# Transformer block with several attention branches and product-key experts

A Trainium2 kernel in Tile, and a series of changes to it. Each change is traced through the code, then its result is given.

Activations lie with features on the partitions, eight tiles of 512 tokens; `fetch` loads a weight block by DMA, splits it into a high and a low part, and `mm3` sums three matmuls per block in PSUM. In the expert layer `route` finds each token's experts with VectorE, `gate_set` and `products` turn them into gate matrices with TensorE, and these go to the DRAM tensor `Gd`. The first 128 tokens gather expert rows through GpSimd in `sparse`; the other 384 run densely over 128 expert blocks, some computed early by `ahead` and parked in `stash`. The last loops load gates and early results, weigh them and accumulate `down` over all blocks. Semaphores and slots are assigned from tile accesses, and `manual_schedule` holds the named engines to program order.

## The inputs

The reference program's inputs, by name, type and shape:

~~~text
x: float32 [1, 512, 1024]
mem: float32 [1, 256, 1024]
g_norm: float32 [1, 6, 1024]
g_mem: float32 [1, 1024]
w_in: float32 [1, 1024, 5376]
attn_sinks: float32 [1, 8]
w_spatial: float32 [1, 4, 128, 128]
b_spatial: float32 [1, 4, 128]
g_sgu: float32 [1, 512]
w_pool: float32 [1, 4, 128, 128]
pool_scale: float32 [1, 512]
w_branch: float32 [1, 3, 512, 1024]
w_out: float32 [1, 1024, 1024]
w_q_mem: float32 [1, 1024, 512]
w_kv_mem: float32 [1, 1024, 1024]
w_o_mem: float32 [1, 512, 1024]
w_up: float32 [1, 1024, 4096]
w_down: float32 [1, 4096, 1024]
c_2: float32 [1, 1024]
positions_2: int32 [1, 512]
w_ada_2: float32 [1024, 6144]
b_ada_2: float32 [6144]
norm1_g_2: float32 [1024]
w_in_2: float32 [1024, 2216]
mla_qa_g_2: float32 [384]
mla_kva_g_2: float32 [256]
w_uq_2: float32 [384, 768]
w_ukv_2: float32 [256, 1024]
mla_q_g_2: float32 [96]
mla_k_g_2: float32 [96]
fox_q_g_2: float32 [64]
fox_k_g_2: float32 [64]
b_f_2: float32 [8]
w_o_2: float32 [1024, 1024]
norm2_g_2: float32 [1024]
w_pq_2: float32 [1024, 2048]
sub_keys_2: float32 [8, 2, 128, 128]
peer_u_2: float32 [16384, 1024]
peer_v_2: float32 [16384, 1024]
~~~

## The kernel

This version passes the check below. Parts that the changes do not touch are left out, as marked.

~~~python
import math
from contextlib import ExitStack
import numpy as np
import concourse.bass as bass
import concourse.tile as tile
from concourse import mybir
from concourse._compat import with_exitstack
import concourse._compat as _compat
def _warn_once_fixed(msg, *args, **kwargs):
    kwargs.pop("level", None)
    pass
_compat.warn_once_per_call_stack = _warn_once_fixed
_compat.log.warn_once_per_call_stack = _warn_once_fixed
try:
    import concourse.bass as _b
    _b.log.warn_once_per_call_stack = _warn_once_fixed
except Exception:
    pass
FT = mybir.dt.float32
FR = mybir.dt.float32r
BF = mybir.dt.bfloat16
F16 = mybir.dt.float16
I32 = mybir.dt.int32
U32 = mybir.dt.uint32
AF = mybir.ActivationFunctionType
OP = mybir.AluOpType
AX = mybir.AxisListType
PSUM = bass.MemoryType.PSUM
DRAM = bass.MemoryType.DRAM
S = 512
D = 1024
KT = 8
EPS = 1e-6
NEG = -1e30
P_LAYOUT = [
# ... lines 36 to 44 left out
P_N = _n
C_LAYOUT = [
# ... lines 47 to 54 left out
C_N = _n
# ... lines 56 to 58 left out
    def put(name, a):
        a = np.asarray(a, f)
        c[:, C_COL[name]:C_COL[name] + a.shape[1]] = a
# ... lines 62 to 80 left out
def pack_fm(w, tiles):
    k = w.shape[0] // 128
    cols = np.concatenate(tiles)
    a = w[:, cols].reshape(k, 128, len(tiles), 128)
    return np.ascontiguousarray(a.transpose(2, 1, 0, 3))
def rng_tiles(lo, hi):
    return [np.arange(i, i + 128) for i in range(lo, hi, 128)]
def col(v):
    return np.asarray(v).reshape(-1, 128).T
# ... lines 90 to 144 left out
    def put(name, b):
        b = np.asarray(b)
        b = b.reshape(128, -1)
        p[:, P_COL[name]:P_COL[name] + b.shape[1]] = b
# ... lines 149 to 177 left out
def tile_kernel(ctx, tc, I, out):
    nc = tc.nc
    V, A, G, T = nc.vector, nc.scalar, nc.gpsimd, nc.tensor
    per = ctx.enter_context(tc.tile_pool(name="per", bufs=1))
    dram = ctx.enter_context(tc.tile_pool(name="dram", bufs=1, space=DRAM))
# ... lines 183 to 185 left out
    def open_psum(**bufs):
        st = ExitStack()
        pl.psum = st.enter_context(tc.tile_pool(name="psum", bufs=1, space=PSUM, reuse_waits="tile"))
        pl.banks = bufs
        return st
    def ps(name, tag, shape=(128, 512)):
        return pl.psum.tile(list(shape), FT, name=name, tag=tag, bufs=pl.banks[tag])
    x = per.tile([128, KT, S], FT, name="x")
    prm = per.tile([128, P_N], FT, name="prm")
    cst = per.tile([128, C_N], FT, name="cst")
    nc.sync.dma_start(x[:, 0], I["xT"][:, 0])
    nc.sync.dma_start(prm, I["params"])
    def P(name, j=0, n=1):
        return prm[:, P_COL[name] + j:P_COL[name] + j + n]
    def C(name, j=0, n=1):
        return cst[:, C_COL[name] + j:C_COL[name] + j + n]
    ident = C("ident", 0, 128)
    one = C("one")
    def g(name, dt=FT, shape=(128, 512)):
        return pl.g.tile(list(shape), dt, name=name, tag="g")
    def small(name, n, dt=FT):
        if n <= 8:
            return pl.sm.tile([128, n], dt, name=name, tag="s", bufs=40)
        return pl.sm.tile([128, n], dt, name=name, tag="sb", bufs=6)
    def split(h, l, src, scale=None, eng=None):
        if scale is None:
            A.activation(h, src, AF.Copy)
            (eng or V).tensor_tensor(l, src, h.bitcast(FT), op=OP.subtract)
        else:
            A.activation(h, src, AF.Copy, scale=scale)
            V.scalar_tensor_tensor(l, src, scale, h.bitcast(FT), op0=OP.mult, op1=OP.subtract)
    fillers = []
    pl.fill = .34
    count = [0]
    def fetch(ap, n=1024, eng=None):
        r = pl.w.tile([128, 1024], FT, name="wr", tag="wr", bufs=pl.nr)
        nc.sync.dma_start(r[:, :n], ap)
        h = pl.w.tile([128, 1024], FR, name="wh", tag="wh", bufs=pl.nh)
        l = pl.w.tile([128, 1024], FR, name="wl", tag="wl", bufs=pl.nh)
        split(h[:, :n], l[:, :n], r[:, :n], eng=eng)
        count[0] += pl.fill
        if fillers and count[0] > .999:
            count[0] -= 1
            fillers.pop(0)()
        return h[:, :n], l[:, :n]
    events, clock = [], [0]
    def tick():
        clock[0] += 1
        while events and events[0][0] <= clock[0]:
            events.pop(0)[1]()
    def at_times(times, steps):
        events.extend([(clock[0] + after, f) for after, f in zip(times, steps)])
        events.sort(key=lambda e: e[0])
    def settle(done=None, c=None):
        while events and (done is None or c.start not in done):
            events.pop(0)[1]()
    def mm3(o, pairs, first=True, last=True):
        n = len(pairs)
        for j, ((wh, wl), (xh, xl)) in enumerate(pairs):
            T.matmul(o, wh, xh, start=first and j == 0, stop=False)
            T.matmul(o, wh, xl, start=False, stop=False)
            T.matmul(o, wl, xh, start=False, stop=last and j == n - 1)
            tick()
    def linear(w, X, tag="mm"):
        h, l = w if isinstance(w, tuple) else fetch(w, len(X) * 128)
        h = h.rearrange("p (k c) -> p k c", c=128)
        l = l.rearrange("p (k c) -> p k c", c=128)
        o = ps("acc", tag)
        mm3(o, [((h[:, j], l[:, j]), X[j]) for j in range(len(X))])
        return o
    def linear2(w, X):
        k = len(X)
        h, l = w if isinstance(w, tuple) else fetch(w, 2 * k * 128)
        h = h.rearrange("p (m k c) -> p m k c", m=2, k=k)
        l = l.rearrange("p (m k c) -> p m k c", m=2, k=k)
        for a in range(2):
            o = ps("acc", "mm")
            mm3(o, [((h[:, a, j], l[:, a, j]), X[j]) for j in range(k)])
            yield o
    def ss_cols(o, sq, rhs):
        for t in range(sq.shape[-1] // 128):
            T.matmul(o[:, t], sq[:, t * 128:(t + 1) * 128], rhs, start=True, stop=True)
    def rsqrt_mean(dst, src, n, inv):
        v = small("vv", n)
        V.tensor_scalar(v, src, inv, EPS, op0=OP.mult, op1=OP.add)
        G.tensor_tensor(dst, v, mhalf[:, :n], op=OP.pow)
    def turned(o, src, rows=0):
        T.transpose(o, src, ident[rows:, rows:])
    def ss_turned(dst, o, sq, w):
        for t in range(sq.shape[-1] // 128):
            turned(o[:, t * 128:(t + 1) * 128], sq[:, t * 128:(t + 1) * 128])
        V.tensor_reduce(dst, o[:, :sq.shape[-1]].rearrange("p (c n) -> p c n", n=w), axis=AX.X, op=OP.add)
    def bcast(r, name, tag="tp", nt=4):
        o = ps(name, tag)
        for t in range(nt):
            turned(o[:, t * 128:(t + 1) * 128], r[:, t:t + 1].to_broadcast([128, 128]))
        return o
# ... lines 283 to 294 left out
    class SumSq:
        def __init__(self, width=512, tag="sq"):
            self.acc, self.width, self.tag = None, width, tag
        def add(self, src):
            if self.width == 256:
                q = pl.bd.tile([128, 256], FT, name="sq", tag=self.tag, bufs=3)
# ... lines 301 to 308 left out
    pl.sm = st1.enter_context(tc.tile_pool(name="small", bufs=1))
    pl.w = st1.enter_context(tc.tile_pool(name="weights", bufs=1))
    pl.nr, pl.nh = 3, 4
    stg1 = ExitStack()
    pl.bd = stg1.enter_context(tc.tile_pool(name="boundary", bufs=1))
    pl.g = stg1.enter_context(tc.tile_pool(name="generic", bufs=32))
    sta = ExitStack()
    adp = sta.enter_context(tc.tile_pool(name="ada", bufs=1))
    st_ps = open_psum(mm=4, sc=2, tp=2)
    ada = {}
    def ada_unit(c, k):
        def run():
            r = pl.w.tile([128, 1024], FT, name="wr", tag="wr", bufs=pl.nr)
            nc.sync.dma_start(r, I["w_ada"][k * 128:(k + 1) * 128, c * 1024:(c + 1) * 1024])
            if k == 0:
                ada[c] = adp.tile([128, 1024], FT, name="adaacc", tag="adaacc", bufs=1)
# ... lines 325 to 333 left out
    ALL = slice(0, 512)
    pl.tag2 = "tp"
    HALVES = (slice(0, 256), slice(256, 512))
    def run(rests):
        f = rests.pop(0)
        if f:
            f()
    class Gained:
        def __init__(self, j0):
            self.j0, self.X, self.R, self.ss, self.done = j0, [], None, {}, set()
# ... lines 344 to 354 left out
            def rest():
                V.scalar_tensor_tensor(l[:, c], x[:, k, c], gain, h[:, c].bitcast(FT), op0=OP.mult, op1=OP.subtract)
            return rest
        def sums(self, c=ALL):
            self.r = token_rstd(self.ss[c.start].acc, D, nt=(c.stop - c.start) // 128, name="nr", tag=pl.tag2)
        def finish(self, c=ALL):
            n = (c.stop - c.start) // 128
            rp = bcast(self.r, "nrb", nt=n, tag=pl.tag2)
            if self.R is None:
                self.R = g("R")
            V.tensor_copy(self.R[:, c], rp[:, :n * 128])
            return self.R
    class Collect:
        def __init__(self, j0, c=ALL):
            self.j0, self.c, self.n = j0, c, c.stop - c.start
            self.ys, self.ss = {}, SumSq(self.n)
        def take(self, m, o, keep):
            self.ss.add(o)
            A.activation(keep, o, AF.Copy, scale=P("g_norm", self.j0 + m))
            self.ys[m] = keep
        def sums(self):
            self.r = token_rstd(self.ss.acc, D, nt=self.n // 128, name="pr")
        def finish(self, then):
            rp = bcast(self.r, "prb", nt=self.n // 128)[:, :self.n]
            rests = []
            for k in range(KT):
# ... lines 381 to 384 left out
                if len(rests) > (self.n == 256):
                    run(rests)
            while rests:
                run(rests)
    def there_and_back(w, first=()):
        held = list(first)
        for m in range(KT):
            if m >= len(held):
                held.append(fetch(w[m]))
            yield HALVES[0], m, held[m]
        for m in range(KT - 1, -1, -1):
            yield HALVES[1], m, held[m] if m >= KT - 4 else fetch(w[m])
    def part(X, c):
        return [(h[:, c], l[:, c]) for h, l in X]
    def norms(times, y, n, c):
        def start(f, *a):
            return lambda: f(*a)
        steps = [start(n.sums, c), start(n.finish, c)]
        if y is not None:
            steps = [y.sums, start(y.finish, n.take)] + steps
        at_times(times, steps)
    def linears_halved(ws_, n):
# ... lines 407 to 415 left out
        return os_
    w_first = [fetch(I["w_in"][m]) for m in (10,)]
    for k in range(1, KT):
        nc.sync.dma_start(x[:, k], I["xT"][:, k])
        if k == 2:
            w_first.append(fetch(I["w_in"][11]))
    nc.sync.dma_start(cst, I["consts"])
    w_first += [fetch(I["w_in"][m]) for m in (12, 13)]
    n0 = Gained(0)
    for k in range(KT):
        n0.take(k)()
    X = n0.X
    identr = per.tile([128, 128], FR, name="identr")
    V.tensor_copy(identr, ident)
    identb = per.tile([128, 128], BF, name="identb")
    V.tensor_copy(identb, ident)
    maskw = per.tile([128, 256], BF, name="maskw")
    G.memset(maskw, 0.0)
    G.memset(maskw[0:64, 192:256], NEG)
    G.memset(maskw[64:128, 0:64], NEG)
    maskc = per.tile([128, 128], BF, name="maskc")
    io = per.tile([128, 128], FT, name="io")
    G.iota(io, pattern=[[1, 128]], base=0, channel_multiplier=-1, allow_small_or_imprecise_dtypes=True)
    V.tensor_scalar(maskc, io, 0.0, NEG, op0=OP.is_gt, op1=OP.mult)
    mhalf = per.tile([128, 64], FT, name="mhalf")
    G.memset(mhalf, -0.5)
    mod = per.tile([128, 48], FT, name="mod")
    silc = per.tile([128, 8], FT, name="silc")
    first_p = [linear(w, X) for w in w_first[:1]]
    n0.sums()
    R = n0.finish()
    first_p += [linear(w, X) for w in w_first[1:]]
    st2 = ExitStack()
    br = st2.enter_context(tc.tile_pool(name="branches", bufs=1))
    def proj_in(m):
        return linear(I["w_in"][m], X)
    def branch_tiles():
        h = br.tile([128, 4, 512], FR, name="bh", tag="bh", bufs=2)
        l = br.tile([128, 4, 512], FR, name="bl", tag="bl", bufs=2)
        return h, l
# ... lines 456 to 459 left out
    bs = g("bs").rearrange("p (g i) -> p g i", g=4)
    nc.sync.dma_start(bs, bass.AP(tensor=I["b_s"].tensor, offset=I["b_s"].offset, ap=[[0, 128], [128, 4], [1, 128]]))
    gs = g("gs")
    nc.sync.dma_start(gs, bass.AP(tensor=I["g_sgu"].tensor, offset=I["g_sgu"].offset, ap=[[0, 128], [1, 512]]))
    def gelu_in(o):
        z = g("suz")
        V.tensor_tensor(z, o, R, op=OP.mult)
        A.activation(z, z, AF.Gelu_apprx_tanh)
        return z
# ... lines 469 to 572 left out
    NG = 8
# ... lines 574 to 576 left out
    def gate(j):
        if j >= len(order):
            return
        n, m = order[j]
        o = proj_in(18 + n * 8 + m)
        t = br.tile([128, 512], FT, name="gate", tag="gate", bufs=NG)
        V.tensor_tensor(t, o, R, op=OP.mult)
        A.activation(t, t, AF.Tanh, scale=0.5)
        gate_of[n, m] = t
# ... lines 586 to 605 left out
    for gi, w in enumerate((2, 4, 8, 16)):
        o = proj_in(14 + gi)
        c = br.tile([128, 528], FT, name="pc", tag="pc", bufs=2)
# ... lines 609 to 612 left out
        while step < w:
            lo += step
            b = br.tile([128, 528], FT, name="pb", tag="pb", bufs=2)
# ... lines 616 to 628 left out
    M = []
# ... lines 630 to 645 left out
    mp_ = st2.enter_context(tc.tile_pool(name="mem", bufs=1, reuse_waits="tile"))
    mem = mp_.tile([128, KT, 256], FT, name="mem")
    nc.sync.dma_start(mem, I["memT"])
    MX = []
    mh = mp_.tile([128, KT, 256], FR, name="mh_")
    ml = mp_.tile([128, KT, 256], FR, name="ml_")
# ... lines 652 to 656 left out
    Rm = mp_.tile([128, 256], FT, name="Rm")
    rms = []
    def mem_norm():
        rms.append(token_rstd(mss.acc, D, nt=2, name="nmr"))
        rm_p = bcast(rms[0], "nmb", nt=2)
        V.tensor_copy(Rm, rm_p[:, :256])
    mk = mp_.tile([128, 4, 256], FT, name="mk")
    mv = mp_.tile([128, 2, 512], FT, name="mv")
# ... lines 665 to 690 left out
    X = n2.X
    sc_m = 1.0 / math.sqrt(128)
    OM = []
    qms, pms = {}, {}
    def mem_query(hd):
        o = linear(I["w_q_mem"][hd], X)
        qms[hd] = g("qm")
        settle()
        V.tensor_tensor(qms[hd], o, n2.R, op=OP.mult)
    def mem_scores(hd):
        p = pms[hd] = mp_.tile([128, 4, 256], FT, name="pm", tag="pm", bufs=2)
# ... lines 702 to 766 left out
    X, R = n4.X, n4.R
# ... lines 768 to 770 left out
    tab = st3.enter_context(tc.tile_pool(name="tables", bufs=1, reuse_waits="tile", side="right"))
    st2 = ExitStack()
    ff = st2.enter_context(tc.tile_pool(name="ffn", bufs=1, reuse_waits="tile"))
    yacc = ff.tile([128, KT, 512], FT, name="yacc")
    MAGIC = 12582912.0
# ... lines 776 to 794 left out
    def table(sn, cs, a, b, sgn, more, name):
# ... lines 796 to 801 left out
        t = tab.tile([128, 512], FT, name=name, tag=name)
# ... lines 803 to 816 left out
    for gr in range(4):
        U = []
        for m in range(8):
# ... lines 820 to 824 left out
            h = ff.tile([128, 512], FR, name="uh", tag="uh", bufs=10)
            l = ff.tile([128, 512], FR, name="ul", tag="ul", bufs=10)
# ... lines 827 to 841 left out
    class Modulated:
        def __init__(self, gname, sh, scl):
            self.g1 = small("g1", 8)
            self.sh = sh
            V.scalar_tensor_tensor(self.g1, mod[:, scl * 8:scl * 8 + 8], 1.0, P(gname, 0, 8), op0=OP.add, op1=OP.mult)
            self.X, self.ss, self.done = [], {}, set()
        def take(self, k, c=ALL):
            if c.start not in self.ss:
                self.ss[c.start] = SumSq(c.stop - c.start, "sq2")
            self.ss[c.start].add(x[:, k, c])
        def sums(self, c=ALL):
            self.r = token_rstd(self.ss[c.start].acc, D, nt=(c.stop - c.start) // 128, name="mr", tag=pl.tag2)
        def finish(self, c=ALL):
# ... lines 855 to 857 left out
            for k in range(KT):
                if len(self.X) == k:
                    self.X.append(pl.X())
                t = pl.bd.tile([128, 256], FT, name="mt", tag="mt", bufs=3)
# ... lines 862 to 872 left out
    def fetch_u(ap):
        r = pl.w.tile([128, 1024], FT, name="wr", tag="wr", bufs=pl.nr)
        nc.sync.dma_start(r, ap)
        parts = []
        for c in (slice(0, 512), slice(512, 1024)):
            h, l = (ff.tile([128, 512], FR, name=n, tag=n, bufs=10) for n in ("uh", "ul"))
            split(h, l, r[:, c])
            parts.append((h, l))
        return parts
# ... lines 882 to 899 left out
    X = m1.X
# ... lines 901 to 903 left out
    at = st2.enter_context(tc.tile_pool(name="attn", bufs=1, reuse_waits="tile"))
    x1 = dram.tile([128, KT, S], FT, name="x1")
    nc.sync.dma_start(x1, x)
    fq, fk = [x[:, m] for m in range(4)], [x[:, 4 + m] for m in range(4)]
    rf = at.tile([128, 64], FT, name="rf", tag="rf")
    vfox = at.tile([128, 4, 512], FT, name="vfox")
    sums = []
    def fox_sums():
        m, s = sums.pop(0)
        fp_ = ps("fss", "tp")
        v = small("fss_", 8)
        ss_turned(v, fp_, s, 64)
        rsqrt_mean(rf[:, m * 8:m * 8 + 8], v, 8, 1.0 / 64)
# ... lines 917 to 933 left out
    class LowRank:
        def __init__(self, gname, dim, name):
            self.gname, self.dim, self.name, self.parts, self.ss = gname, dim, name, [], SumSq()
        def take(self, o):
            h, l = g(self.name + "h", FR), g(self.name + "l", FR)
            split(h, l, o, P(self.gname, len(self.parts)))
            self.ss.add(o)
            self.parts.append((h, l))
        def finish(self):
            r = at.tile([128, 4], FT, name=self.name + "r", tag=self.name + "r")
            o = ps("lr_p", "tp")
            v = small("lr_", 4)
            ss_turned(v, o, self.ss.acc, 128)
            rsqrt_mean(r, v, 4, 1.0 / self.dim)
            return r
# ... lines 949 to 953 left out
    CKV, CQ = ckv.parts, cq.parts
# ... lines 955 to 972 left out
    krot = at.tile([128, 512], FT, name="krot")
# ... lines 974 to 978 left out
    for m in range(4):
        o = ps("acc", "mm")
        mm3(o, [((h[:, m, k], l[:, m, k]), CKV[k]) for k in range(2)])
        zz = at.tile([128, 512], FT, name="kn", tag="kn", bufs=4)
# ... lines 983 to 990 left out
    vmla = at.tile([128, 4, 512], FT, name="vmla")
# ... lines 992 to 1000 left out
    rk = at.tile([128, 32], FT, name="rk", tag="rk")
    rsqrt_mean(rk, ks, 32, 1.0 / 96)
    fc = at.tile([8, 512], FT, name="fc", tag="fc")
    nfc = at.tile([8, 512], FT, name="nfc", tag="nfc")
# ... lines 1005 to 1027 left out
    def forget_sums(z, tri):
        cp = ps("fc_p", "tp")
        for t in range(4):
            T.matmul(cp[:8, t * 128:], z[:, t * 8:(t + 1) * 8], tri[:, :512 - t * 128],
                     start=t == 0, stop=t == 3, skip_group_check=True)
        A.activation(fc, cp[:8], AF.Copy)
        A.activation(nfc, cp[:8], AF.Copy, scale=-1.0)
# ... lines 1035 to 1038 left out
    SEG = [0, 128, 384, 768]
    PSEG = [0, 512, 896, 1152]
    ATT = {}
    def start_head(i):
        p = at.tile([128, 1280], FT, name="ap", tag="ap", bufs=AP)
        if i % 2 == 0:
            sums_[i // 2] = small("asm", 8).rearrange("p (t a) -> p t a", a=2)
        ATT[i] = (p, small("anm", 4), sums_[i // 2])
# ... lines 1047 to 1060 left out
    def turn_keys(i, n_):
        p = ATT[i][0]
        if i not in PT:
            PT[i] = at.tile([128, 1280], FT, name="apt", tag="apt", bufs=2)
# ... lines 1065 to 1076 left out
    def scale_out(j):
        r = sums_.pop(j)
        V.reciprocal(r, r)
        RS[j] = at.tile([128, 512], FT, name="ox", tag="ox", bufs=1)
        A.activation(RS[j].rearrange("p (t a c) -> p t a c", t=4, a=2),
                     r[:, :, :, None].to_broadcast([128, 4, 2, 64]), AF.Copy)
    def values(j):
# ... lines 1084 to 1088 left out
        rb = at.tile([128, 512], FT, name="ob", tag="ob", bufs=2)
# ... lines 1090 to 1097 left out
        def rest():
            V.tensor_tensor(rb, o, rb, op=OP.mult)
            O[j] = g("oh", FR), g("ol", FR)
            split(*O[j], rb)
# ... lines 1102 to 1104 left out
    AP = 3
# ... lines 1106 to 1108 left out
    RX = {}
    def fox_scale(i):
        j = (i - 8) // 2
        for k, c0 in enumerate((j * 8, 32 + j * 8)):
            RX[i, k] = g("rx")
            A.activation(RX[i, k].rearrange("p (t c) -> p t c", c=64),
                         rf[:, c0:c0 + 8, None].to_broadcast([128, 8, 64]), AF.Copy)
    def fox_norm(zt, rx, parts_):
        o = ps("fb_p", "tp")
        for t in range(4):
            turned(o[:, t * 128:(t + 1) * 128], rx[:, t * 128:(t + 1) * 128])
        for y, r, gain in parts_:
            if gain is None:
                V.tensor_tensor(y[r], zt[r], o[r], op=OP.mult)
            else:
                V.scalar_tensor_tensor(y[r], zt[r], gain[r], o[r], op0=OP.mult, op1=OP.mult)
    def queries_load(j):
        h, l = fetch(I["w_uq"][j], 768)
        wuq[j] = (h.rearrange("p (m k c) -> p m k c", m=2, k=3), l.rearrange("p (m k c) -> p m k c", m=2, k=3))
# ... lines 1128 to 1169 left out
        def rest():
            kh = g("kh")
            lo, hi = slice(0, 64), slice(64, 128)
            nr, rr = (hi, lo) if a else (lo, hi)
            V.tensor_tensor(kh[nr], kn[j][nr], kb_p[nr], op=OP.mult)
            V.tensor_tensor(kh[rr], krot[rr], kb_p[rr], op=OP.mult)
            V.scalar_tensor_tensor(rq, rq, 96.0 ** -0.5, rcq, op0=OP.mult, op1=OP.mult)
            Q[i] = (qh, kh, rq)
# ... lines 1178 to 1192 left out
    O = {}
# ... lines 1194 to 1208 left out
    for k in range(16):
# ... lines 1210 to 1235 left out
        if k > 12:
            w_next.append(fetch(I["w_o"][k - 13]))
        if seq[k] % 2:
            scale_out(seq[k] // 2)
# ... lines 1240 to 1243 left out
    values(7)
    later.pop()()
    st_ps.close()
    st_ps = open_psum(mm=5, tp=3)
    O = [O[j] for j in range(8)]
# ... lines 1249 to 1251 left out
    hx = hs.enter_context(tc.tile_pool(name="h2", bufs=1, reuse_waits="tile", side="right"))
    pl.X = lambda: (hx.tile([128, 512], FR, name="hh", tag="hh", bufs=8),
                    hx.tile([128, 512], FR, name="hl", tag="hl", bufs=8))
    pl.tag2 = "tp"
    m2 = Modulated("norm2", 3, 4)
    for c, m, (h, l) in there_and_back(I["w_o"], w_next):
# ... lines 1258 to 1263 left out
        if m == 7 - c.start // 256 * 7:
            if c.start:
                w_next = [fetch(I["w_pq"][m]) for m in range(3)]
            norms((14, 19), None, m2, c)
    first_p = linears_halved(w_next, m2)
    settle()
    X = m2.X
    stg1.close()
    st_ps.close()
    NT, ND = 128, 384
    DENSE = slice(NT, 512)
    stg1 = ExitStack()
    pl.g = stg1.enter_context(tc.tile_pool(name="generic2", bufs=4, reuse_waits="tile"))
    sp = stg1.enter_context(tc.tile_pool(name="sparse", bufs=1, reuse_waits="tile"))
    st_ps = open_psum(mm=3, sc=3, tp=2)
    XD = part(X, DENSE)
    SP0, SPN, BUD, ST, CUT = 12, 32, 3.5, 3, 59
    ROWS = ((1, 1, 1, 1, 1, 1, 1, 0), (1, 1, 1, 1, 1, 1, 1, 1))
    AHEAD = [e for e in range(4, 128) if e % 4 < 2]
    FIRST = AHEAD + [0, 1, 2, 3, 6]
    NB = len(AHEAD)
    xd = dram.tile([128, 4, D], FT, name="xd")
    Gd = dram.tile([32, 128, 12, 4, 32], FT, name="Gd")
    stash = dram.tile([NB, 128, ND], FT, name="stash")
    def up(w, dst):
        h, l = w
        h = h.rearrange("p (k c) -> p k c", c=128)
        l = l.rearrange("p (k c) -> p k c", c=128)
        o = ps("acc", "mm")[:, :ND]
        mm3(o, [((h[:, j], l[:, j]), XD[j]) for j in range(KT)])
        A.activation(dst, o, AF.Gelu_apprx_tanh)
    def ua():
        return pl.g.tile([128, ND], FT, name="ua", tag="ua")
    st2 = ExitStack()
    rt = st2.enter_context(tc.tile_pool(name="route", bufs=1, reuse_waits="tile"))
    st4 = ExitStack()
    rs = st4.enter_context(tc.tile_pool(name="scores", bufs=1, reuse_waits="tile", side="right"))
    iota = C("iota", 0, 128)
    iota4 = rt.tile([128, 128, 4], F16, name="iota4")
    V.tensor_copy(iota4, iota[:, :, None].to_broadcast([128, 128, 4]))
    iotar = rt.tile([128, 16, 16], BF, name="iotar")
    V.tensor_copy(iotar, iota[:, :16, None].to_broadcast([128, 16, 16]))
    BIGN = -3.0e38
    v16s = [rt.tile([128, 16, 16], FT, name="v16", tag="v16", bufs=4) for _ in range(4)]
    i16s = [rt.tile([128, 16, 16], U32, name="i16", tag="i16", bufs=4) for _ in range(4)]
    for b in range(4):
        QP = []
        for m in range(b * 4, b * 4 + 4):
            o = first_p[m] if m < 3 else linear(I["w_pq"][m], X)
            z = rs.tile([128, 512], FT, name="qp", tag="qp", bufs=8)
            A.activation(z, o, AF.Copy)
            QP.append(z)
        skT = rs.tile([128, 4, 128], FT, name="skT", tag="skT", bufs=2)
        nc.sync.dma_start(skT, I["skT"][:, b * 4:b * 4 + 4])
        for tt in range(4):
            v16, i16 = v16s[tt], i16s[tt]
            o = ps("scp", "sc")
            sc = rs.tile([128, 4, 128], FT, name="scr", tag="scr", bufs=2)
            for a in range(4):
                T.matmul(o[:, a * 128:(a + 1) * 128], QP[a][:, tt * 128:(tt + 1) * 128], skT[:, a], start=True, stop=True)
            A.activation(sc.rearrange("p a n -> p (a n)"), o, AF.Copy)
            for a in range(4):
                hp = b * 4 + a
# ... lines 1327 to 1332 left out
    for tt in range(4):
        for q4 in range(2):
# ... lines 1335 to 1337 left out
            z = pl.g.tile([128, 512], FT, name="ua", tag="ua")
            A.activation(z, o, AF.Copy)
            nc.sync.dma_start(xd[:, tt, q4 * 512:(q4 + 1) * 512], z)
    g2d = dram.tile([128, D], FT, name="g2d")
    for q4 in range(2):
        o = ps("g2_p", "tp")
        for j in range(4):
            c = 40 + q4 * 4 + j
            turned(o[:, j * 128:(j + 1) * 128], mod[:, c:c + 1].to_broadcast([128, 128]))
        z = pl.g.tile([128, 512], FT, name="ua", tag="ua")
        A.activation(z, o, AF.Copy)
        nc.sync.dma_start(g2d[:, q4 * 512:(q4 + 1) * 512], z)
    htok = sp.tile([128, 1024], FT, name="htok")
# ... lines 1351 to 1358 left out
    urow, vrow = (sp.tile([128, 128], I32, name=n) for n in ("urow", "vrow"))
    sgate, sdot = (sp.tile([128, 128], FT, name=n) for n in ("sgate", "sdot"))
    ysp = sp.tile([128, 1024], FT, name="ysp")
    v_rows = I["peer_v"].rearrange("a b d -> (a b) d")
    def row_of(table, rows, k):
        r = sp.tile([128, 1024], FT, name="row", tag="row", bufs=NROW)
        G.indirect_dma_start(out=r, out_offset=None, in_=table,
                             in_offset=bass.IndirectOffsetOnAxis(ap=rows[:, k:k + 1], axis=0))
        return r
    def sparse_dot(k, r):
        V.scalar_tensor_tensor(r, r, 1.0, htok, op0=OP.mult, op1=OP.mult, accum_out=sdot[:, k:k + 1])
        if k % 16 == 15:
            c = sdot[:, k - 15:k + 1]
            A.activation(c, c, AF.Gelu_apprx_tanh)
    def sparse_weight(h):
        c = slice(h * 16, h * 16 + 16)
        V.tensor_tensor(sgate[:, c], sgate[:, c], sdot[:, c], op=OP.mult)
    def sparse_add(k, r):
        if k == 0:
            V.tensor_scalar(ysp, r, sgate[:, 0:1], None, op0=OP.mult)
        else:
            V.scalar_tensor_tensor(ysp, r, sgate[:, k:k + 1], ysp, op0=OP.mult, op1=OP.add)
    NROW, LAG = 4, 3
    todo, due = [], []
    for k in range(144):
        if k < 128:
            todo.append((False, k))
        if k >= 16:
            todo.append((True, k - 16))
    def sparse(n=1):
        for _ in range(n):
            if todo:
                v, k = todo.pop(0)
                due.append((v, k, row_of(v_rows if v else I["peer_u_rows"], vrow if v else urow, k)))
            if due and (len(due) > LAG or not todo):
                v, k, r = due.pop(0)
                if v:
                    if k % 16 == 0:
                        sparse_weight(k // 16)
                    sparse_add(k, r)
                else:
                    sparse_dot(k, r)
    st4 = ExitStack()
    rg = st4.enter_context(tc.tile_pool(name="gates", bufs=1, reuse_waits="tile", side="right"))
    after_up = []
    ETs, GGs, stgs = {}, {}, {}
    def small3(name, dt=FT):
        return rt.tile([128, 128], dt, name=name, tag=name, bufs=1)
    def route(tt):
        v16, i16 = v16s[tt], i16s[tt]
        ib = rt.tile([128, 16, 16], BF, name="ib", tag="ib", bufs=1)
        V.tensor_copy(ib, i16)
        vp = v16.rearrange("p (h s) k -> p h s k", s=2)
        s1, s2 = vp[:, :, 0], vp[:, :, 1]
        cand = rt.tile([128, 8, 80], FT, name="cand", tag="cand", bufs=1)
        V.tensor_tensor(cand[:, :, 0:16], s1[:, :, 0:1].to_broadcast([128, 8, 16]), s2, op=OP.add)
        V.tensor_tensor(cand[:, :, 16:72].rearrange("p h (i j) -> p h i j", j=8),
                        s1[:, :, 1:8, None].to_broadcast([128, 8, 7, 8]),
                        s2[:, :, None, 0:8].to_broadcast([128, 8, 7, 8]), op=OP.add)
        V.tensor_tensor(cand[:, :, 72:80], s1[:, :, 8:16], s2[:, :, 0:1].to_broadcast([128, 8, 8]), op=OP.add)
        yield 1.1
        ts_ = rt.tile([128, 8, 16], FT, name="ts_", tag="ts_", bufs=1)
        pi = rt.tile([128, 8, 16], U32, name="pi", tag="pi", bufs=1)
        for h0 in range(0, 8, 2):
# ... lines 1423 to 1430 left out
                V.max(ts_[:, h, 8:16], cand[:, h])
            for h in two:
                V.max_index(pi[:, h, 8:16], ts_[:, h, 8:16], cand[:, h])
            yield 1.5
        ex = sgate if tt == 0 else small3("ex")
        exv = ex.rearrange("p (h k) -> p h k", k=16)
        V.tensor_tensor(exv, ts_, ts_[:, :, 0:1].to_broadcast([128, 8, 16]), op=OP.subtract)
        A.activation(ex, ex, AF.Exp)
        pf, fl, w8, jj, ii = (small3(n) for n in ("pf", "fl", "w8", "jj", "ii"))
        V.tensor_copy(pf, pi.rearrange("p h k -> p (h k)"))
        V.tensor_scalar(fl, pf, 0.125, 1.4375, op0=OP.mult, op1=OP.subtract)
        V.tensor_scalar(fl, fl, MAGIC, MAGIC, op0=OP.add, op1=OP.subtract)
        V.tensor_scalar(w8, pf, 72.0, 0.0, op0=OP.subtract, op1=OP.max)
        V.scalar_tensor_tensor(ii, fl, 0.0, w8, op0=OP.max, op1=OP.add)
        V.scalar_tensor_tensor(jj, fl, -8.0, pf, op0=OP.mult, op1=OP.add)
        V.scalar_tensor_tensor(jj, jj, 8.0, w8, op0=OP.subtract, op1=OP.subtract)
        V.tensor_scalar(fl, pf, 8.0, 8.0, op0=OP.is_ge, op1=OP.mult)
        V.tensor_tensor(jj, jj, fl, op=OP.add)
        V.tensor_scalar(fl, pf, 16.0, 8.0, op0=OP.is_ge, op1=OP.mult)
        V.tensor_tensor(jj, jj, fl, op=OP.subtract)
        yield 2.0
        iv = ib.rearrange("p (h s) k -> p h s k", s=2)
        E = []
        for side, rank in ((0, ii), (1, jj)):
            rb = small3("rb", BF)
            V.tensor_copy(rb, rank)
            e = small3("e%d" % side)
            oh = rt.tile([128, 8, 16, 16], BF, name="oh", tag="oh", bufs=1)
            V.tensor_tensor(oh, rb.rearrange("p (h k) -> p h k", k=16)[:, :, None, :].to_broadcast([128, 8, 16, 16]),
                            iotar[:, None].to_broadcast([128, 8, 16, 16]), op=OP.is_equal)
            yield 1.3
            V.tensor_tensor(oh, oh, iv[:, :, side, :, None].to_broadcast([128, 8, 16, 16]), op=OP.mult)
            yield 2.2
            for n in (8, 4, 2):
                V.tensor_tensor(oh[:, :, :n], oh[:, :, :n], oh[:, :, n:2 * n], op=OP.add)
            V.tensor_tensor(e.rearrange("p (h k) -> p h k", k=16), oh[:, :, 0], oh[:, :, 1], op=OP.add)
            E.append(e)
            yield 1.3
        sm = small("gsm", 8)
        V.reduce_sum(sm, exv, axis=AX.X)
        V.reciprocal(sm, sm)
        V.tensor_tensor(exv, exv, sm[:, :, None].to_broadcast([128, 8, 16]), op=OP.mult)
        if tt == 0:
            V.scalar_tensor_tensor(pf, E[0], 128.0, E[1], op0=OP.mult, op1=OP.add)
            V.tensor_copy(urow, pf)
            V.scalar_tensor_tensor(fl, E[1], 128.0, E[0], op0=OP.mult, op1=OP.add)
            V.tensor_copy(vrow, fl)
            yield 1.2
            return
        et = rt.tile([128, 32, 2, 4], F16, name="et", tag="et", bufs=2)
        gsc = rt.tile([128, 128], FT, name="gsc", tag="gsc", bufs=2)
        def turn():
            tp_ = ps("rt_p", "sc")
            for j, src in enumerate((E[0], E[1], ex)):
                turned(tp_[:, j * 128:(j + 1) * 128], src)
            A.activation(et, tp_[:, :256].rearrange("p (a g t) -> p g a t", a=2, t=4), AF.Copy)
            A.activation(gsc, tp_[:, 256:384], AF.Copy, scale=16384.0)
        after_up.append(turn)
        yield 0
        gg = rt.tile([128, 32, 2, 4], F16, name="gg", tag="gg", bufs=2)
        gsv = gsc.rearrange("p (g t) -> p g t", t=4)
        V.tensor_copy(gg[:, :, 0], gsv)
        V.tensor_tensor(gg[:, :, 1], gsv, gg[:, :, 0], op=OP.subtract)
        ETs[tt], GGs[tt] = et, gg
        yield 0.3
    B8 = [128, 4, 128, 4]
    def by_token(v, g):
        return v[:, g:g + 2].rearrange("p g a t -> p (g a) t")[:, :, None, :].to_broadcast(B8)
    def gate_set(tt, bl, t8):
        g = bl * 8 + t8 * 2
        o1, o2 = (rg.tile(B8, F16, name=n, tag=n, bufs=2) for n in ("oh1", "oh2"))
        V.tensor_tensor(o1, iota4[:, None].to_broadcast(B8), by_token(ETs[tt], g), op=OP.is_equal)
        for g4 in range(2):
            V.tensor_tensor(o2[:, 2 * g4:2 * g4 + 2],
                            o1[:, 2 * g4 + 1:2 * g4 + 2].to_broadcast([128, 2, 128, 4]),
                            by_token(GGs[tt], g)[:, 2 * g4:2 * g4 + 2], op=OP.mult)
        def products():
            if t8 == 0:
                stgs[0] = rg.tile([128, 128, 32], FT, name="stg", tag="stg", bufs=2)
            stg = stgs[0]
            for g4 in range(2):
                gp = ps("gp", ("tp", "sc")[g4]).rearrange("p (t e) -> p t e", t=4)
                for a in range(4):
                    T.matmul(gp[:, a], o1[:, 2 * g4, :, a], o2[:, 2 * g4, :, a], start=True, stop=False)
                    T.matmul(gp[:, a], o1[:, 2 * g4, :, a], o2[:, 2 * g4 + 1, :, a], start=False, stop=True)
                t4 = t8 * 8 + g4 * 4
                A.activation(stg[:, :, t4:t4 + 4].rearrange("p e t -> p t e"), gp, AF.Copy, scale=1.0 / 16384)
            if t8 == 3:
                nc.sync.dma_start(Gd[:, :, tt * 4 - 4 + bl].rearrange("g p e t -> p g e t"),
                                  stg.rearrange("p (g e) t -> p g e t", e=4))
        after_up.append(products)
    def routing():
        yield from route(0)
        nxt = route(1)
        for c in nxt:
            yield c
            if c == 0:
                break
        for tt in range(1, 4):
            now, nxt = nxt, route(tt + 1) if tt < 3 else iter(())
            if tt == 1:
                for _ in range(3):
                    yield next(nxt)
            yield from now
            for bl in range(4):
                for t8 in range(4):
                    gate_set(tt, bl, t8)
                    yield 2.3
                    c = next(nxt, None)
                    if c is not None:
                        yield c
    steps = routing()
    loads, As = {}, {}
    for i in range(3):
        loads[i] = fetch(I["peer_u"][FIRST[i]], eng=G)
    in_order = tc.manual_schedule(engines={nc.gpsimd.engine, nc.vector.engine, nc.tensor.engine, nc.scalar.engine})
    in_order.__enter__()
    spent = [0.0]
    def ahead(i):
        e2 = FIRST[i]
        if i and i + 2 < len(FIRST):
            loads[i + 2] = fetch(I["peer_u"][FIRST[i + 2]], eng=G if i < CUT else V)
        if i >= SP0 and i < NB:
            sparse((i - SP0 + 1) * SPN // (NB - SP0) - (i - SP0) * SPN // (NB - SP0))
        while spent[0] < BUD * (i + 1 - ST):
            c = next(steps, None)
            if not c:
                break
            spent[0] += c
        t = ua()
        up(loads.pop(i), t)
        if i < NB:
            nc.sync.dma_start(stash[i], t)
        else:
            As[e2 // 4, e2 % 4] = t
        while after_up:
            after_up.pop(0)()
    for i in range(CUT):
        ahead(i)
    assert next(steps, None) is None
    st4.close()
    st2.close()
    st2 = ExitStack()
    ex_ = st2.enter_context(tc.tile_pool(name="experts", bufs=1, reuse_waits="tile"))
    g2b = ex_.tile([128, D], FT, name="g2b")
    nc.sync.dma_start(g2b, g2d)
    rows_out = out.rearrange("(t p) d -> p t d", p=128)
    def back(tt):
        return x[:, 2 * tt:2 * tt + 2].rearrange("p a c -> p (a c)")
    def leave(tt, c, y):
        z = pl.g.tile([128, 512], FT, name="ua", tag="ua")
        xr = back(tt)[:, c]
        V.tensor_tensor(z, y, g2b[:, c], op=OP.mult)
        V.tensor_tensor(xr, xr, z, op=OP.add)
        nc.sync.dma_start(rows_out[:, tt, c], xr)
    def sparse_out():
        for half in range(2):
            c = slice(half * 512, half * 512 + 512)
            leave(0, c, ysp[:, c])
    Gs, Ws, VVs, ups = {}, {}, {}, {}
    def gates_load(gr):
        Gs[gr] = ex_.tile([128, 12, 4, 32], FT, name="Gt", tag="Gt", bufs=2)
        nc.sync.dma_start(Gs[gr], Gd[gr])
        for j in range(4):
            if gr * 4 + j in AHEAD:
                As[gr, j] = ua()
                nc.sync.dma_start(As[gr, j], stash[AHEAD.index(gr * 4 + j)])
    def up_load(gr, j):
        ups[gr, j] = fetch(I["peer_u"][gr * 4 + j], eng=V)
    def up_now(gr, j):
        As[gr, j] = ua()
        up(ups.pop((gr, j)), As[gr, j])
    pend = []
    def weigh(gr, j):
        a = As.pop((gr, j))
        V.tensor_tensor(a.rearrange("p (b t) -> p b t", t=32), a.rearrange("p (b t) -> p b t", t=32),
                        Gs[gr][:, :, j], op=OP.mult)
        h = ex_.tile([128, ND], FR, name="ah", tag="ah", bufs=8)
        l = ex_.tile([128, ND], FR, name="al", tag="al", bufs=8)
        A.activation(h, a, AF.Copy)
        pend.append(lambda: V.tensor_tensor(l, a, h.bitcast(FT), op=OP.subtract))
        Ws[gr, j] = (h, l)
    def rest():
        while pend:
            pend.pop(0)()
    def down_load(n, eng=None):
        r = back(n % 4)
        nc.sync.dma_start(r, I["peer_v"][n])
        h = ex_.tile([128, 1024], FR, name="vh", tag="vh", bufs=4)
        l = ex_.tile([128, 1024], FR, name="vl", tag="vl", bufs=4)
        split(h, l, r, eng=eng)
        VVs[n] = (h, l)
    def down(n, todo_):
        vh, vl = VVs[n]
        wh, wl = Ws[n // 4, n % 4]
        for k, (w, v) in enumerate(((wh, vh), (wl, vh), (wh, vl))):
            for tt, half in todo_:
                T.matmul(kept[tt, half], w[:, tt * 128:(tt + 1) * 128], v[:, half * 512:half * 512 + 512],
                         start=n == 0 and k == 0, stop=n == 127 and k == 2, skip_group_check=True)
    UP, UPL, WEIGH = {1: 2, 4: 3}, {1: 2, 5: 3}, {1: 0, 3: 1, 5: 2, 7: 3}
    gates_load(0)
    for n in range(2):
        down_load(n)
    for i in range(CUT, len(FIRST)):
        ahead(i)
        if NB < i <= NB + 4:
# ... lines 1637 to 1642 left out
    with tc.manual_schedule(engines={nc.gpsimd.engine, nc.vector.engine}):
        gates_load(1)
        up_load(1, 3)
        for n in range(128):
            gr, j = n // 4, n % 4
            for half in range(2):
                i = 2 * j + half
                if half == 0 and n + 2 < 128:
                    down_load(n + 2, V)
                if i in UP and gr < 31 and (gr + 1, UP[i]) not in As:
                    up_now(gr + 1, UP[i])
                if i in WEIGH and gr < 31:
                    weigh(gr + 1, WEIGH[i])
                if n < 126:
                    down(n, [(tt, half) for tt in range(3)])
                sparse(ROWS[gr % 2][i])
                rest()
                if i in UPL and gr < 30:
                    up_load(gr + 2, UPL[i])
                if i == 6 and gr < 30:
                    gates_load(gr + 2)
            if n == 123:
                sparse(300)
            if n == 125:
                nc.sync.dma_start(back(0), xd[:, 0])
                nc.sync.dma_start(back(1), xd[:, 1])
                sparse_out()
        for tt in range(3):
            for half in range(2):
                for n in (126, 127):
                    down(n, [(tt, half)])
                if tt == 0 and half == 0:
                    nc.sync.dma_start(back(2), xd[:, 2])
                    nc.sync.dma_start(back(3), xd[:, 3])
# ... lines 1677 to 1682 left out
def kernel(**inputs):
# ... lines 1684 to 1687 left out
    arrays = {f"in_{n}_dram": np.ascontiguousarray(a) for n, a in lay_out({k: np.asarray(v) for k, v in inputs.items()}).items()}
    nc = _bacc.Bacc("TRN2", target_bir_lowering=False, num_devices=1)
    I = {n[3:-5]: nc.dram_tensor(n, a.shape, _mybir.dt.from_np(a.dtype), kind="ExternalInput").ap()
         for n, a in arrays.items()}
    out = nc.dram_tensor("out_0_dram", (S, D), FT, kind="ExternalOutput").ap()
# ... lines 1693 to 1698 left out
~~~

## The check

Each version is built for the chip and then run in the instruction-level simulator with its race detector on. The run must end, and the outputs must be finite and agree with the reference within bounds. A version can fail by a data race (a PSUM bank conflict among them), a semaphore race, a deadlock, NaN or inf, wrong values, a read of memory that it has not written, or a refusal by the build. The simulator fills memory that was never written with NaN and refuses most reads of bytes that still belong to an earlier tile. Tile gives a tile its slot at its first write; tiles of one tag take their slots in the order in which the code first writes them, while other ready work may be reordered; a deadlock over slots is found when the kernel is built.

## Change 1, to the kernel above

~~~diff
--- before.py
+++ after.py
@@ -217,7 +217,7 @@
     fillers = []
     pl.fill = .34
     count = [0]
-    def fetch(ap, n=1024, eng=None):
+    def fetch(ap, n=1024, eng=None, later_=None):
         r = pl.w.tile([128, 1024], FT, name="wr", tag="wr", bufs=pl.nr)
         nc.sync.dma_start(r[:, :n], ap)
         h = pl.w.tile([128, 1024], FR, name="wh", tag="wh", bufs=pl.nh)
@@ -1277,9 +1277,10 @@
     sp = stg1.enter_context(tc.tile_pool(name="sparse", bufs=1, reuse_waits="tile"))
     st_ps = open_psum(mm=3, sc=3, tp=2)
     XD = part(X, DENSE)
-    SP0, SPN, BUD, ST, CUT = 12, 32, 3.5, 3, 59
-    ROWS = ((1, 1, 1, 1, 1, 1, 1, 0), (1, 1, 1, 1, 1, 1, 1, 1))
-    AHEAD = [e for e in range(4, 128) if e % 4 < 2]
+    SP0, SPN, BUD, ST, CUT = 12, 40, 3.05, 3, 69
+    THREE = range(2, 32, 3)
+    AHEAD = [e for e in range(4, 128) if e % 4 < 2 or (e % 4 == 2 and e // 4 in THREE)]
+    ROWS = {False: (1, 1, 1, 1, 1, 1, 1, 0), True: (1, 1, 0, 1, 1, 1, 0, 1)}
     FIRST = AHEAD + [0, 1, 2, 3, 6]
     NB = len(AHEAD)
     xd = dram.tile([128, 4, D], FT, name="xd")
@@ -1299,8 +1300,8 @@
     st4 = ExitStack()
     rs = st4.enter_context(tc.tile_pool(name="scores", bufs=1, reuse_waits="tile", side="right"))
     iota = C("iota", 0, 128)
-    iota4 = rt.tile([128, 128, 4], F16, name="iota4")
-    V.tensor_copy(iota4, iota[:, :, None].to_broadcast([128, 128, 4]))
+    iota2 = rt.tile([128, 128, 2], F16, name="iota2")
+    V.tensor_copy(iota2, iota[:, :, None].to_broadcast([128, 128, 2]))
     iotar = rt.tile([128, 16, 16], BF, name="iotar")
     V.tensor_copy(iotar, iota[:, :16, None].to_broadcast([128, 16, 16]))
     BIGN = -3.0e38
@@ -1477,33 +1478,32 @@
             V.tensor_copy(vrow, fl)
             yield 1.2
             return
-        et = rt.tile([128, 32, 2, 4], F16, name="et", tag="et", bufs=2)
+        et = rt.tile([128, 64, 2, 2], F16, name="et", tag="et", bufs=2)
         gsc = rt.tile([128, 128], FT, name="gsc", tag="gsc", bufs=2)
         def turn():
             tp_ = ps("rt_p", "sc")
             for j, src in enumerate((E[0], E[1], ex)):
                 turned(tp_[:, j * 128:(j + 1) * 128], src)
-            A.activation(et, tp_[:, :256].rearrange("p (a g t) -> p g a t", a=2, t=4), AF.Copy)
+            A.activation(et, tp_[:, :256].rearrange("p (a g t) -> p g a t", a=2, t=2), AF.Copy)
             A.activation(gsc, tp_[:, 256:384], AF.Copy, scale=16384.0)
         after_up.append(turn)
         yield 0
-        gg = rt.tile([128, 32, 2, 4], F16, name="gg", tag="gg", bufs=2)
-        gsv = gsc.rearrange("p (g t) -> p g t", t=4)
+        gg = rt.tile([128, 64, 2, 2], F16, name="gg", tag="gg", bufs=2)
+        gsv = gsc.rearrange("p (g t) -> p g t", t=2)
         V.tensor_copy(gg[:, :, 0], gsv)
         V.tensor_tensor(gg[:, :, 1], gsv, gg[:, :, 0], op=OP.subtract)
         ETs[tt], GGs[tt] = et, gg
         yield 0.3
-    B8 = [128, 4, 128, 4]
+    B8 = [128, 8, 128, 2]
     def by_token(v, g):
-        return v[:, g:g + 2].rearrange("p g a t -> p (g a) t")[:, :, None, :].to_broadcast(B8)
+        return v[:, g:g + 4].rearrange("p g a t -> p (g a) t")[:, :, None, :].to_broadcast(B8)
     def gate_set(tt, bl, t8):
-        g = bl * 8 + t8 * 2
+        g = bl * 16 + t8 * 4
         o1, o2 = (rg.tile(B8, F16, name=n, tag=n, bufs=2) for n in ("oh1", "oh2"))
-        V.tensor_tensor(o1, iota4[:, None].to_broadcast(B8), by_token(ETs[tt], g), op=OP.is_equal)
-        for g4 in range(2):
-            V.tensor_tensor(o2[:, 2 * g4:2 * g4 + 2],
-                            o1[:, 2 * g4 + 1:2 * g4 + 2].to_broadcast([128, 2, 128, 4]),
-                            by_token(GGs[tt], g)[:, 2 * g4:2 * g4 + 2], op=OP.mult)
+        V.tensor_tensor(o1, iota2[:, None].to_broadcast(B8), by_token(ETs[tt], g), op=OP.is_equal)
+        V.tensor_tensor(o2.rearrange("p (g a) e t -> p g a e t", a=2),
+                        o1.rearrange("p (g a) e t -> p g a e t", a=2)[:, :, 1:2].to_broadcast([128, 4, 2, 128, 2]),
+                        by_token(GGs[tt], g).rearrange("p (g a) e t -> p g a e t", a=2), op=OP.mult)
         def products():
             if t8 == 0:
                 stgs[0] = rg.tile([128, 128, 32], FT, name="stg", tag="stg", bufs=2)
@@ -1511,8 +1511,9 @@
             for g4 in range(2):
                 gp = ps("gp", ("tp", "sc")[g4]).rearrange("p (t e) -> p t e", t=4)
                 for a in range(4):
-                    T.matmul(gp[:, a], o1[:, 2 * g4, :, a], o2[:, 2 * g4, :, a], start=True, stop=False)
-                    T.matmul(gp[:, a], o1[:, 2 * g4, :, a], o2[:, 2 * g4 + 1, :, a], start=False, stop=True)
+                    j, t = 2 * (2 * g4 + a // 2), a % 2
+                    T.matmul(gp[:, a], o1[:, j, :, t], o2[:, j, :, t], start=True, stop=False)
+                    T.matmul(gp[:, a], o1[:, j, :, t], o2[:, j + 1, :, t], start=False, stop=True)
                 t4 = t8 * 8 + g4 * 4
                 A.activation(stg[:, :, t4:t4 + 4].rearrange("p e t -> p t e"), gp, AF.Copy, scale=1.0 / 16384)
             if t8 == 3:
@@ -1596,6 +1597,8 @@
                 As[gr, j] = ua()
                 nc.sync.dma_start(As[gr, j], stash[AHEAD.index(gr * 4 + j)])
     def up_load(gr, j):
+        if gr * 4 + j in AHEAD:
+            return
         ups[gr, j] = fetch(I["peer_u"][gr * 4 + j], eng=V)
     def up_now(gr, j):
         As[gr, j] = ua()
@@ -1649,13 +1652,13 @@
                 i = 2 * j + half
                 if half == 0 and n + 2 < 128:
                     down_load(n + 2, V)
-                if i in UP and gr < 31 and (gr + 1, UP[i]) not in As:
+                if i in UP and gr < 31 and (gr + 1, UP[i]) in ups:
                     up_now(gr + 1, UP[i])
                 if i in WEIGH and gr < 31:
                     weigh(gr + 1, WEIGH[i])
                 if n < 126:
                     down(n, [(tt, half) for tt in range(3)])
-                sparse(ROWS[gr % 2][i])
+                sparse(ROWS[gr + 1 in THREE][i])
                 rest()
                 if i in UPL and gr < 30:
                     up_load(gr + 2, UPL[i])
~~~

The change computes a third expert ahead in ten of the groups, retunes the step counts, and lays the one-hot tiles out with two tokens innermost instead of four. Two things are to be checked: whether products picks from o1 and o2 the token that each stg column stands for, and whether gates_load, up_load and up_now together give each As entry one writer within the four ua slots.

`et` is [128, 64, 2, 2], and the view with `a=2, t=2` has 64 groups, two sides and two tokens. `by_token` folds four groups from `g = bl * 16 + t8 * 4` into eight rows: row 2q holds `E[0]` of pair q, row 2q + 1 its `E[1]`. `o2` multiplies row 2q + 1 of `o1` by both halves of the gate. With `j, t = 2 * (2 * g4 + a // 2), a % 2` the token is 2 × (16bl + 4t8 + 2g4 + a // 2) + a % 2 = 32bl + 8t8 + 4g4 + a, which is column `t4` + a of block bl.

`up_load` returns for an expert in `AHEAD`, and `up_now` needs a key in `ups`, so `gates_load` alone writes those entries. Expert 6 is in neither; `ahead` writes its `As[1, 2]`.

At `i == 6`, `gates_load(gr + 2)` takes at most three `ua` tiles, and of group gr + 1 only j = 3 is unweighed: four tiles on four slots. Elsewhere `up_now` of j = 2 makes three live, and that of j = 3, after the weighings at 1 and 3, makes two.

Verdict: it passes the check.

Result: the version passed the check.

## Change 2, to the kernel above

~~~diff
--- before.py
+++ after.py
@@ -1483,7 +1483,7 @@
             tp_ = ps("rt_p", "sc")
             for j, src in enumerate((E[0], E[1], ex)):
                 turned(tp_[:, j * 128:(j + 1) * 128], src)
-            A.activation(et, tp_[:, :256].rearrange("p (a g t) -> p g a t", a=2, t=4), AF.Copy)
+            A.activation(et, tp_[:, :256].rearrange("p (a g t) -> p g a t", a=2, t=2), AF.Copy)
             A.activation(gsc, tp_[:, 256:384], AF.Copy, scale=16384.0)
         after_up.append(turn)
         yield 0
~~~

The change makes turn split the transposed tp_ columns into groups of two tokens instead of four when it copies them into et. Two things are to be checked: whether the view of tp_ has the same shape as the tile et that A.activation writes, and whether et then holds each token's two indices where by_token reads them for gate_set.

The tile stays `et = rt.tile([128, 32, 2, 4], F16, ...)`, while the view of `tp_[:, :256]` with `a=2, t=2` is [128, 64, 2, 2]. Both name 256 elements per partition. The Trainium skill's page "SBUF — State Buffer" says that an operand is a start address with its own step and count pairs, so the two patterns pair off in stream order although their dimensions differ.

The view delivers `E[a]` of token 2g + t at position 4g + 2a + t. `by_token` still reads `et` at position 8G + 4a + t, expecting `E[a]` of token 4G + t. Row `et[G, 0]` therefore holds `E[0]` of tokens 4G and 4G + 1, then `E[1]` of the same two; row `et[G, 1]` holds the same for tokens 4G + 2 and 4G + 3.

For token 4G the first index is right, but the second is `E[0]` of token 4G + 2. For token 4G + 2 the first index is `E[1]` of token 4G. Every one of the 384 dense tokens has one index in each pair taken from another token, so `gate_set` marks the wrong experts and `products` puts the gates there; finite but wrong sums follow.

Verdict: it gives wrong values.

Result: the version gave wrong values.

~~~text
output 0 (1, 512, 1024): relative error 4.581e-01 (under 2e-2 is asked for); farthest at (0, 407, 351): 23.288549423217773 for -3.1579692363739014
~~~

## Change 3, on top of change 1

This one passes the check and is taken as given; some later changes start from it.

~~~diff
--- before.py
+++ after.py
@@ -222,7 +222,11 @@
         nc.sync.dma_start(r[:, :n], ap)
         h = pl.w.tile([128, 1024], FR, name="wh", tag="wh", bufs=pl.nh)
         l = pl.w.tile([128, 1024], FR, name="wl", tag="wl", bufs=pl.nh)
-        split(h[:, :n], l[:, :n], r[:, :n], eng=eng)
+        if later_ is None:
+            split(h[:, :n], l[:, :n], r[:, :n], eng=eng)
+        else:
+            A.activation(h[:, :n], r[:, :n], AF.Copy)
+            later_.append(lambda e: e.tensor_tensor(l[:, :n], r[:, :n], h[:, :n].bitcast(FT), op=OP.subtract))
         count[0] += pl.fill
         if fillers and count[0] > .999:
             count[0] -= 1
@@ -427,14 +431,14 @@
     X = n0.X
     identr = per.tile([128, 128], FR, name="identr")
     V.tensor_copy(identr, ident)
-    identb = per.tile([128, 128], BF, name="identb")
+    identb = pl.bd.tile([128, 128], BF, name="identb")
     V.tensor_copy(identb, ident)
-    maskw = per.tile([128, 256], BF, name="maskw")
+    maskw = pl.bd.tile([128, 256], BF, name="maskw")
     G.memset(maskw, 0.0)
     G.memset(maskw[0:64, 192:256], NEG)
     G.memset(maskw[64:128, 0:64], NEG)
-    maskc = per.tile([128, 128], BF, name="maskc")
-    io = per.tile([128, 128], FT, name="io")
+    maskc = pl.bd.tile([128, 128], BF, name="maskc")
+    io = pl.bd.tile([128, 128], FT, name="io")
     G.iota(io, pattern=[[1, 128]], base=0, channel_multiplier=-1, allow_small_or_imprecise_dtypes=True)
     V.tensor_scalar(maskc, io, 0.0, NEG, op0=OP.is_gt, op1=OP.mult)
     mhalf = per.tile([128, 64], FT, name="mhalf")
@@ -1405,6 +1409,7 @@
     ETs, GGs, stgs = {}, {}, {}
     def small3(name, dt=FT):
         return rt.tile([128, 128], dt, name=name, tag=name, bufs=1)
+    TOPK = 1.5
     def route(tt):
         v16, i16 = v16s[tt], i16s[tt]
         ib = rt.tile([128, 16, 16], BF, name="ib", tag="ib", bufs=1)
@@ -1432,7 +1437,7 @@
                 V.max(ts_[:, h, 8:16], cand[:, h])
             for h in two:
                 V.max_index(pi[:, h, 8:16], ts_[:, h, 8:16], cand[:, h])
-            yield 1.5
+            yield TOPK
         ex = sgate if tt == 0 else small3("ex")
         exv = ex.rearrange("p (h k) -> p h k", k=16)
         V.tensor_tensor(exv, ts_, ts_[:, :, 0:1].to_broadcast([128, 8, 16]), op=OP.subtract)
@@ -1459,8 +1464,10 @@
             oh = rt.tile([128, 8, 16, 16], BF, name="oh", tag="oh", bufs=1)
             V.tensor_tensor(oh, rb.rearrange("p (h k) -> p h k", k=16)[:, :, None, :].to_broadcast([128, 8, 16, 16]),
                             iotar[:, None].to_broadcast([128, 8, 16, 16]), op=OP.is_equal)
+            w = rt.tile([128, 8, 16, 16], BF, name="wide", tag="wide", bufs=1)
+            A.activation(w, iv[:, :, side, :, None].to_broadcast([128, 8, 16, 16]), AF.Copy)
             yield 1.3
-            V.tensor_tensor(oh, oh, iv[:, :, side, :, None].to_broadcast([128, 8, 16, 16]), op=OP.mult)
+            V.tensor_tensor(oh, oh, w, op=OP.mult)
             yield 2.2
             for n in (8, 4, 2):
                 V.tensor_tensor(oh[:, :, :n], oh[:, :, :n], oh[:, :, n:2 * n], op=OP.add)
@@ -1543,21 +1550,25 @@
     steps = routing()
     loads, As = {}, {}
     for i in range(3):
-        loads[i] = fetch(I["peer_u"][FIRST[i]], eng=G)
+        loads[i] = fetch(I["peer_u"][FIRST[i]], eng=V)
     in_order = tc.manual_schedule(engines={nc.gpsimd.engine, nc.vector.engine, nc.tensor.engine, nc.scalar.engine})
     in_order.__enter__()
-    spent = [0.0]
+    spent, lows = [0.0], []
     def ahead(i):
         e2 = FIRST[i]
         if i and i + 2 < len(FIRST):
-            loads[i + 2] = fetch(I["peer_u"][FIRST[i + 2]], eng=G if i < CUT else V)
+            loads[i + 2] = fetch(I["peer_u"][FIRST[i + 2]], later_=lows)
         if i >= SP0 and i < NB:
             sparse((i - SP0 + 1) * SPN // (NB - SP0) - (i - SP0) * SPN // (NB - SP0))
+        top = False
         while spent[0] < BUD * (i + 1 - ST):
             c = next(steps, None)
             if not c:
                 break
             spent[0] += c
+            top = top or c == TOPK
+        while lows:
+            lows.pop(0)(G if top else V)
         t = ua()
         up(loads.pop(i), t)
         if i < NB:
~~~

## Change 4, on top of change 3

~~~diff
--- before.py
+++ after.py
@@ -1464,10 +1464,8 @@
             oh = rt.tile([128, 8, 16, 16], BF, name="oh", tag="oh", bufs=1)
             V.tensor_tensor(oh, rb.rearrange("p (h k) -> p h k", k=16)[:, :, None, :].to_broadcast([128, 8, 16, 16]),
                             iotar[:, None].to_broadcast([128, 8, 16, 16]), op=OP.is_equal)
-            w = rt.tile([128, 8, 16, 16], BF, name="wide", tag="wide", bufs=1)
-            A.activation(w, iv[:, :, side, :, None].to_broadcast([128, 8, 16, 16]), AF.Copy)
             yield 1.3
-            V.tensor_tensor(oh, oh, w, op=OP.mult)
+            V.tensor_tensor(oh, oh, iv[:, :, side, :, None].to_broadcast([128, 8, 16, 16]), op=OP.mult)
             yield 2.2
             for n in (8, 4, 2):
                 V.tensor_tensor(oh[:, :, :n], oh[:, :, :n], oh[:, :, n:2 * n], op=OP.add)
~~~

The change removes the wide tile and its ScalarE copy, and has the multiply into oh read the broadcast view of ib directly. Two things are to be checked: whether the view iv broadcasts to the shape and the element order of oh, and whether ib still holds the same tile's indices when that multiply runs, given its single slot and the interleaved route generators.

`oh` is [128, 8, 16, 16] in the order head, candidate, slot: the comparison broadcasts `rb` over the candidate axis and `iotar` holds the candidate number there. `iv` is `ib` seen as head, side, candidate; `iv[:, :, side, :, None]` is [128, 8, 16, 1], broadcast over the slot axis. Element (h, a, k) is thus multiplied by the index of candidate a of head h, the value that the copy into `wide` carried in the same dtype. The halvings over `n` then sum the candidate axis. `w` had no other reader.

`ib` has one slot, written at the start of `route` and last read by the multiply of side 1, before `yield 0` or the end of `route(0)`. `routing` finishes `route(0)` first, then drives `route(1)` to its `yield 0`, and only then asks `route(2)` for three steps. `route(2)` has 11 of its 14 steps left for 16 gate sets, so it ends before `route(3)` begins.

Writer and readers of `ib` stand on VectorE, held to program order, and the next `ib` is first written after the last multiply on the old one.

Verdict: it passes the check.

Result: the version passed the check.

## Change 5, on top of change 3

~~~diff
--- before.py
+++ after.py
@@ -1557,18 +1557,14 @@
     def ahead(i):
         e2 = FIRST[i]
         if i and i + 2 < len(FIRST):
-            loads[i + 2] = fetch(I["peer_u"][FIRST[i + 2]], later_=lows)
+            loads[i + 2] = fetch(I["peer_u"][FIRST[i + 2]], eng=G if i < CUT else V)
         if i >= SP0 and i < NB:
             sparse((i - SP0 + 1) * SPN // (NB - SP0) - (i - SP0) * SPN // (NB - SP0))
-        top = False
         while spent[0] < BUD * (i + 1 - ST):
             c = next(steps, None)
             if not c:
                 break
             spent[0] += c
-            top = top or c == TOPK
-        while lows:
-            lows.pop(0)(G if top else V)
         t = ua()
         up(loads.pop(i), t)
         if i < NB:
~~~

The change makes ahead subtract the low half inside fetch, on GpSimd before CUT and on VectorE after it, and drops the deferred list. Two things are to be checked: whether GpSimd, held to program order, can run each subtraction and each gather of sparse without a cyclic wait over slots, and whether every l that up reads is written once the draining of lows is gone.

In `ahead(i)` the code order is the weight DMA, the ScalarE copy to h, the GpSimd subtraction to l, the gathers and dots of `sparse`, the routing steps, then `up`. The subtraction waits for the DMA and the copy, both earlier lines. Weights i, i + 1 and i + 2 are alive, three pairs of the four that `pl.nh` gives, and the pair replaced was last read by `up` of an earlier call. The r replaced was last read by the copy and the subtraction of an earlier `fetch`.

A gather takes one of `NROW` = 4 row slots. With `LAG` = 3, `due` reaches four rows and VectorE consumes the oldest before the next gather is written. Each wait on GpSimd therefore points at an earlier line, as do those on the other held engines, so no circle forms.

`fetch` is now called without `later_`, which leaves it `None`, so `split` writes h and l inside the call. The first three weights are fetched before `in_order` opens, with `eng=V`; calls 1 to 74 fetch weights 3 to 76. `lows` stays empty and nothing reads it, and every pair that `up` pops has both parts written.

Verdict: it passes the check.

Result: the version passed the check.

## Change 6, to the kernel above

~~~diff
--- before.py
+++ after.py
@@ -1277,9 +1277,10 @@
     sp = stg1.enter_context(tc.tile_pool(name="sparse", bufs=1, reuse_waits="tile"))
     st_ps = open_psum(mm=3, sc=3, tp=2)
     XD = part(X, DENSE)
-    SP0, SPN, BUD, ST, CUT = 12, 32, 3.5, 3, 59
-    ROWS = ((1, 1, 1, 1, 1, 1, 1, 0), (1, 1, 1, 1, 1, 1, 1, 1))
-    AHEAD = [e for e in range(4, 128) if e % 4 < 2]
+    SP0, SPN, BUD, ST, CUT = 12, 40, 3.05, 3, 69
+    THREE = range(2, 32, 3)
+    AHEAD = [e for e in range(4, 128) if e % 4 < 2 or (e % 4 == 2 and e // 4 in THREE)]
+    ROWS = {False: (1, 1, 1, 1, 1, 1, 1, 0), True: (1, 1, 0, 1, 1, 1, 0, 1)}
     FIRST = AHEAD + [0, 1, 2, 3, 6]
     NB = len(AHEAD)
     xd = dram.tile([128, 4, D], FT, name="xd")
~~~

The change adds a third expert to AHEAD in ten groups, resets the pacing constants, and turns ROWS into a dictionary keyed by False and True. Two things are to be checked: whether ROWS[gr % 2] finds an entry for every group, and whether the weights that up_load fetches give back their wr, wh and wl slots for an expert that up_now passes over because As holds it.

The keys of `ROWS` are `False` and `True`, and `gr % 2` is 0 or 1. In Python 0 equals `False` and 1 equals `True`, with equal hashes, so each of the 32 groups finds a row. Both rows have eight entries for `i` from 0 to 7, and `sparse(300)` at n = 123 drains what is left of 256 gathers. The routing steps have 3.05 × 66 = 201.3 before `CUT`, against 3.5 × 56 = 196 in the kernel above for the same yields, so the assert holds.

Where gr + 2 is in `THREE`, `up_load(gr + 2, 2)` at i = 1 still writes a `wr`, a `wh` and a `wl`. At i = 6 `gates_load(gr + 2)` puts that entry in `As`, and the test in the next group at i = 1 passes over `up_now`. The pair has no matmul reader. A slot is released when all accessors of its tile are done: here the DMA, the ScalarE copy and the VectorE subtraction. The entry left in `ups` is only a Python object. The three early tiles plus j = 3 of the group before fill the four `ua` slots exactly.

Verdict: it passes the check.

Result: the version passed the check.
